# A change to a kernel

A Trainium2 kernel in Tile for eight cores. Each change is traced through the code before it is run; then its result is given, and at the end why.

## The inputs

From the reference program:

~~~python
D_MODEL = 1024
BATCH = 1
SEQ = 512
DEPTH = 2
D_MIX = D_MODEL
CHUNK = 128
A_GROUPS = 4
A_WIDTH = D_MIX // 4
A_HEAD = A_WIDTH // A_GROUPS
B_GROUPS = 4
B_WIDTH = D_MIX // 4
CONV_W = 3
C_HEADS = 4
C_WIDTH = D_MIX // 2
C_HEAD = C_WIDTH // C_HEADS
ROPE_BASE = 10000.0
D_PROJ = 2 * A_WIDTH + 3 * B_WIDTH + 4 * C_WIDTH
D_FF = 2816
MACARON = 0.5
EPS = 1e-6
kernel_name = "hybrid_gmlp_shortconv_retention_macaron"
_drawn_inputs = setup_float32
def setup_float32(seed: int = 0) -> dict:
    key = jax.random.key(0)
    ks = jax.random.split(key, 18)
    f32 = jnp.float32
    def w(k, shape, fan_in):
        return jax.random.normal(k, shape, f32) * (fan_in ** -0.5)
    def gain(k, shape):
        return 1.0 + 0.1 * jax.random.normal(k, shape, f32)
    return {
        "x": jax.random.normal(ks[0], (BATCH, SEQ, D_MODEL), f32),
        "ffn1_norm": gain(ks[1], (DEPTH, D_MODEL)),
        "ffn1_w_gate": w(ks[2], (DEPTH, D_MODEL, D_FF), D_MODEL),
        "ffn1_w_up": w(ks[3], (DEPTH, D_MODEL, D_FF), D_MODEL),
        "ffn1_w_down": w(ks[4], (DEPTH, D_FF, D_MODEL), D_FF),
        "mix_norm": gain(ks[5], (DEPTH, D_MODEL)),
        "w_in": w(ks[6], (DEPTH, D_MODEL, D_PROJ), D_MODEL),
        "gmlp_v_norm": gain(ks[7], (DEPTH, A_WIDTH)),
        "gmlp_w_s": w(ks[8], (DEPTH, A_GROUPS, CHUNK, CHUNK), CHUNK),
        "gmlp_b_s": 1.0 + 0.1 * jax.random.normal(ks[9], (DEPTH, A_GROUPS, CHUNK), f32),
        "conv_w": w(ks[10], (DEPTH, CONV_W, B_WIDTH), CONV_W),
        "ret_gn": gain(ks[11], (DEPTH, C_WIDTH)),
        "w_out": w(ks[12], (DEPTH, D_MIX, D_MODEL), D_MIX),
        "ffn2_norm": gain(ks[13], (DEPTH, D_MODEL)),
        "ffn2_w_gate": w(ks[14], (DEPTH, D_MODEL, D_FF), D_MODEL),
        "ffn2_w_up": w(ks[15], (DEPTH, D_MODEL, D_FF), D_MODEL),
        "ffn2_w_down": w(ks[16], (DEPTH, D_FF, D_MODEL), D_FF),
        "final_norm": gain(ks[17], (D_MODEL,)),
    }
def setup_float32(seed=0):
    import zlib
    import numpy as np
    out = dict(_drawn_inputs(seed))
    spreads = {}
    factors = {}
    for name, (base, spread) in spreads.items():
        noise = np.random.default_rng([zlib.crc32(name.encode()), seed]).standard_normal(out[name].shape)
        drawn = base * np.exp(spread * noise) if base else spread * noise
        out[name] = __import__('jax').numpy.asarray(drawn.astype(out[name].dtype))
    for name, factor in factors.items():
        out[name] = (out[name] * factor).astype(out[name].dtype)
    return out
def setup_inputs():
    return {k: jnp.asarray(v).astype(jnp.bfloat16) for k, v in setup_float32(0).items()}
~~~

## The kernel

This version passes the check below. Lines that stand in the diff are not repeated here, as marked.

~~~python
import math
import ml_dtypes
import numpy as np
import concourse.bass as bass
from concourse import mybir
BF = mybir.dt.bfloat16
F32 = mybir.dt.float32
ALU = mybir.AluOpType
ACT = mybir.ActivationFunctionType
SYNC = mybir.DependencyInfo(mybir.DependencyClass.Sync, mybir.DependencyReason.DATA)
NCORE = 8
S, D, FF = 512, 1024, 2816
FL = FF // NCORE
DEPTH = 2
NCH = 4
KT = D // 128
EPS = 1e-6
MT = [(0, 128), (128, 128), (256, 96)]
PW = 640
ALL8 = ("core_a", "core_b", "hbm")
def input_shard_spec():
    spec = {}
    for f in ("ffn1", "ffn2"):
        spec[f + "_w_gate"] = (None, None, ALL8)
        spec[f + "_w_up"] = (None, None, ALL8)
        spec[f + "_w_down"] = (None, ALL8, None)
    spec["w_in"] = (None, ALL8, None)
    return spec
def _const_bf16():
    ident = np.eye(128, dtype=np.float64)
    a = np.arange(16)
    sel = (np.arange(128)[:, None] % 16 == a[None, :]).astype(np.float64)
    shifts = []
    for i in range(2):
        m = np.zeros((128, 128))
        for t in range(128):
            s = t - 2 + i
            if s >= 0:
                m[s, t] = 1.0
        shifts.append(m)
    halos = []
    for i in range(2):
        m = np.zeros((128, 128))
        for t in range(128):
            s = t - 2 + i
            if s < 0:
                m[128 + s, t] = 1.0
        halos.append(m)
    half = 64
    inv = np.power(np.float32(10000.0), -np.arange(half, dtype=np.float32) / np.float32(half))
    ang = (np.arange(S, dtype=np.float32)[:, None] * inv[None, :]).astype(np.float64)
    cos = np.cos(ang).reshape(NCH, 128, half).transpose(1, 0, 2).reshape(128, NCH * half)
    sin = np.sin(ang).reshape(NCH, 128, half).transpose(1, 0, 2).reshape(128, NCH * half)
    cols = [ident, sel, 0.5 * sel, *shifts, *halos, np.ones((128, 1)), np.zeros((128, 1)), cos, sin]
    return np.ascontiguousarray(np.concatenate(cols, axis=1).astype(ml_dtypes.bfloat16))
def _const_f32():
    ident16 = np.zeros((128, 16))
    ident16[:16] = np.eye(16)
    ones = np.ones((128, 128))
    neghalf = np.full((128, 1), -0.5)
    return np.ascontiguousarray(np.concatenate([ident16, ones, neghalf], axis=1).astype(np.float32))
def _const_core():
    out = np.zeros((NCORE, 128, 132), dtype=np.float64)
    t = np.arange(128)
    for c in range(NCORE):
        h = c // 2
        lg = math.log1p(-(2.0 ** (-5.0 - h)))
        scale = 128.0 ** -0.5
        mask = (t[None, :] >= t[:, None]).astype(np.float64)
        out[c, :, 0:128] = mask * (scale * np.exp(-lg * (t + 1.0)))[:, None]
        out[c, :, 128] = scale * np.exp(lg * (127.0 - t))
        out[c, :, 129] = EPS / np.exp(2.0 * lg * (t + 1.0))
        out[c, :, 130] = np.exp(lg * 128.0)
        out[c, :, 131] = 4.0 * EPS
    return np.ascontiguousarray(out.astype(np.float32))
def kernel(tc, ins, outs):
    nc = tc.nc
    G = [list(range(NCORE))]
    pid = nc.sync.partition_id()
    hd = nc.sync.snap(pid // 2)
    odd = nc.sync.snap(pid % 2)
    pid_v = nc.vector.partition_id()
    cb_np, cf_np, cc_np = _const_bf16(), _const_f32(), _const_core()
    cb_d = nc.inline_tensor(cb_np, name="const_bf")
    cf_d = nc.inline_tensor(cf_np, name="const_f32")
    cc_d = nc.inline_tensor(cc_np, name="const_core")
    import contextlib
    with contextlib.ExitStack() as es:
        cst = es.enter_context(tc.sbuf_pool(name="cst", bufs=1))
# ... lines 90 to 98 stand in the diff
        o = 0
        ident = cb[:, 0:128]
        sel1 = cb[:, 128:144]
        selh = cb[:, 144:160]
        shift = [cb[:, 160:288], cb[:, 288:416], ident]
        halo = [cb[:, 416:544], cb[:, 544:672]]
        ones_b = cb[:, 672:673]
        cosv = cb[:, 674:674 + 256].rearrange("p (n f) -> p n f", n=NCH)
        sinv = cb[:, 930:930 + 256].rearrange("p (n f) -> p n f", n=NCH)
        ident16 = cf[0:16, 0:16]
        ones16 = cf[0:16, 16:144]
        neghalf = cf[:, 144:145]
        decay = cc[:, 0:128]
        zeta = cc[:, 128:129]
        epsc = cc[:, 129:130]
        gamc = cc[:, 130:131]
        eps4 = cc[:, 131:132]
        xs = [cst.tile([128, D], BF, name=f"xs{n}") for n in range(NCH)]
        nc.sync.dma_start(out=xs[0][:], in_=ins["x"][0, 0:128, :])
        nc.sync.dma_start(out=cb[:], in_=cb_d[:])
        nc.sync.dma_start(out=cf[:], in_=cf_d[:])
        gB = cst.tile([128, D], BF, name="gB")
        nc.sync.dma_start(out=gB[:], in_=ins["ffn1_norm"][0:1, :].to_broadcast([128, D]))
        warm = cst.tile([128, 1], F32, name="warm")
        nc.scalar.activation(warm[0:16, :], cf[0:16, 144:145], ACT.Silu)
        W = {}
        def ffn_tiles(l, f):
            W[l, f] = (
                wts.tile([128, KT, FL], BF, name=f"wg{l}{f}"),
                wts.tile([128, KT, FL], BF, name=f"wu{l}{f}"),
                wts.tile([128, 3, D], BF, name=f"wd{l}{f}"),
            )
        def ffn_loads(l, f):
            wg, wu, wd = W[l, f]
            out = []
            for nm, t in (("gate", wg), ("up", wu)):
                src = ins[f"{f}_w_{nm}"][l].rearrange("(k p) f -> p k f", p=128)
                for k in range(0, KT, 4):
                    out.append((t[:, k:k + 4, :], src[:, k:k + 4, :]))
            for j, (m0, mw) in enumerate(MT):
                out.append((wd[0:mw, j, :], ins[f"{f}_w_down"][l, m0:m0 + mw, :]))
            return out
        for l in range(DEPTH):
            for f in ("ffn1", "ffn2"):
                ffn_tiles(l, f)
        def emit_load(pair, after=None):
            d = nc.sync.dma_start(out=pair[0], in_=pair[1])
            if after is not None:
# ... lines 147 to 162 stand in the diff
            ins["mix_norm"][1], ins["ffn2_norm"][1], None,
        ]
        g8 = cst.tile([8, 6, 128], BF, name="g8")
        for i, s_ in enumerate(gsrc):
            src = ins["final_norm"][:] if s_ is None else s_
            nc.sync.dma_start(out=g8[:, i, :], in_=src.rearrange("(k p) -> k p", p=128))
        nc.sync.dma_start(out=cc[:], in_=cc_d[bass.ds(pid, 1)].rearrange("o p f -> (o p) f"))
        wraw = [None] * DEPTH
        wst = [None] * DEPTH
        win = [wts.tile([128, KT, PW], BF, name=f"win{l}") for l in range(DEPTH)]
        wout = [wts.tile([128, D], BF, name=f"wout{l}") for l in range(DEPTH)]
        wsn = [cst.tile([128, 128], BF, name=f"wsn{l}") for l in range(DEPTH)]
        wsT = [cst.tile([128, 128], BF, name=f"wsT{l}") for l in range(DEPTH)]
        bsc = [cst.tile([128, 1], BF, name=f"bsc{l}") for l in range(DEPTH)]
        bsh = [cst.tile([128, 1], F32, name=f"bsh{l}") for l in range(DEPTH)]
        vgB = [cst.tile([128, 32], BF, name=f"vgB{l}") for l in range(DEPTH)]
        cwB = [cst.tile([128, 3, 32], BF, name=f"cwB{l}") for l in range(DEPTH)]
        gnB = [cst.tile([128, 64], BF, name=f"gnB{l}") for l in range(DEPTH)]
        def mix_small_loads(l, after=None):
            def ld(o_, i_):
                emit_load((o_, i_), after)
            ld(wout[l][0:32, :], ins["w_out"][l, bass.ds(pid * 32, 32), :])
            ld(wout[l][32:64, :], ins["w_out"][l, bass.ds(pid * 32 + 256, 32), :])
            ld(wout[l][64:128, :], ins["w_out"][l, bass.ds(pid * 64 + 512, 64), :])
            ld(wsn[l][:], ins["gmlp_w_s"][l, bass.ds(hd, 1)].rearrange("o t s -> (o t) s"))
            ld(bsc[l][:], ins["gmlp_b_s"][l, bass.ds(hd, 1)].rearrange("o (t u) -> (o t) u", u=1))
            ld(vgB[l][:], ins["gmlp_v_norm"][l:l + 1, bass.ds(pid * 32, 32)].to_broadcast([128, 32]))
            ld(gnB[l][:], ins["ret_gn"][l:l + 1, bass.ds(pid * 64, 64)].to_broadcast([128, 64]))
# ... lines 191 to 197 stand in the diff
            nc.gpsimd.affine_select(
                out=wsT[l][:], in_=tmp[:], pattern=[[1, 128]], compare_op=ALU.is_ge,
                fill=0.0, base=0, channel_multiplier=-1,
            )
            nc.vector.tensor_scalar(bsh[l][:], bsc[l][:], 0.5, None, ALU.mult)
        def mix_win_load(l, after=None):
            wraw[l] = wts.tile([128, 3328], BF, name="wraw")
# ... lines 205 to 215 stand in the diff
                for s_ in range(2):
                    cp(dst[:, :, s_, :], src)
            vsrc = r[:, 2304:2816].rearrange("p (h s f) -> p h s f", s=2, f=64)
            for s_ in range(2):
                dst = t[:, :, 256 + 64 * s_:320 + 64 * s_].rearrange("p (h s) f -> p h s f", s=2)
                cp(dst[:, :, 0, :], vsrc[:, :, s_, :])
                cp(dst[:, :, 1, :], vsrc[:, :, 1 - s_, :])
            cp(t[:, :, 384:448], r[:, 2816:3328].rearrange("p (c f) -> p c f", c=8))
            cp(t[:, :, 448:480], r[:, 0:256].rearrange("p (c f) -> p c f", c=8))
            asrc = r[:, 256:512].rearrange("p (h s f) -> p h s f", s=2, f=32)
            for s_ in range(2):
                dst = t[:, :, 480 + 32 * s_:512 + 32 * s_].rearrange("p (h s) f -> p h s f", s=2)
                cp(dst[:, :, 0, :], asrc[:, :, s_, :])
                cp(dst[:, :, 1, :], asrc[:, :, 1 - s_, :])
# ... lines 230 to 235 stand in the diff
        NBLK = 3 * DEPTH
        NS = 2 * NCH * NBLK + DEPTH
        coll = es.enter_context(
            tc.collective(
                replica_groups=G,
                shared_outs=[t[:] for t in recv + xTg + fin + win],
                sems=NS,
            )
        )
        sem_i = [0]
        def exchange(out_ap, in_ap, **kw):
            s_ = coll.sems[sem_i[0]]
# ... lines 248 to 329 stand in the diff
            nc.vector.tensor_tensor(t2[:], qk[:], sn.unsqueeze(1).to_broadcast([128, 4, 64]), ALU.mult)
            rot = act.tile([128, 2, 2, 64], BF, name="rot")
            t1v = t1[:].rearrange("p (q h) f -> p q h f", h=2)
# ... lines 333 to 387 stand in the diff
            nc.vector.scalar_tensor_tensor(z2[:], th[:], 1.0, ab[:, 0:96], ALU.add, ALU.mult)
            st2 = act.tile([128, 6], F32, name="st2")
            mv2 = act.tile([128, 2], F32, name="mv2")
            nc.vector.bn_stats(st2[:], z2[:, 32:96])
            nc.vector.bn_aggr(mv2[:], st2[:])
            ve2 = act.tile([128, 1], F32, name="ve2")
            nc.vector.tensor_scalar(ve2[:], mv2[:, 1:2], 4.0 * EPS, None, ALU.add)
            ra = act.tile([128, 1], F32, name="ra")
# ... lines 396 to 422 stand in the diff
                nc.tensor.matmul(pd[:], yT[:], wout[l][:, j * 512:(j + 1) * 512], start=True, stop=True)
                if j == 0:
# ... lines 425 to 435 stand in the diff
            xr = act.tile([128, 128], F32, name=f"xres{n}")
            nc.vector.tensor_tensor(xr[:], ps[:, 0:128], xres[n][:], ALU.add)
            xres[n] = xr
            sq = act.tile([128, 128], BF, name="sq")
            nc.scalar.activation(sq[:], xr[:], ACT.Square)
# ... lines 441 to 446 stand in the diff
            ms = act.tile([16, 1], F32, name="ms2")
# ... lines 448 to 512 stand in the diff
~~~

## The check

Each version is built for the chip and then run in the instruction-level simulator with its race detector on. The run must end, and the outputs must be finite and agree with the reference within bounds. A version can fail by a data race, a semaphore race, a deadlock, NaN or inf, wrong values, a read of memory that it has not written, or a refusal by the build. The simulator fills memory that was never written with NaN and refuses most reads of bytes that still belong to an earlier tile. Tile gives a tile its slot at its first write; tiles of one tag take their slots in the order in which the code first writes them, while other ready work may be reordered; a deadlock over slots is found when the kernel is built.

## Change 1, to the kernel above

~~~diff
--- before.py
+++ after.py
@@ -90,9 +90,13 @@
         wts = es.enter_context(tc.sbuf_pool(name="wts", bufs=1))
         xch = es.enter_context(tc.sbuf_pool(name="xch", bufs=1))
         act = es.enter_context(tc.sbuf_pool(name="act", bufs=2))
-        pmm = es.enter_context(tc.psum_pool(name="pmm", bufs=4))
+        pmm = es.enter_context(tc.psum_pool(name="pmm", bufs=3))
         pdn = es.enter_context(tc.psum_pool(name="pdn", bufs=2))
-        psm = es.enter_context(tc.psum_pool(name="psm", bufs=2))
+        pss = es.enter_context(tc.psum_pool(name="pss", bufs=1))
+        pmx = es.enter_context(tc.psum_pool(name="pmx", bufs=1))
+        ptp = es.enter_context(tc.psum_pool(name="ptp", bufs=1))
+        EN = mybir.EngineType
+        es.enter_context(tc.manual_schedule(engines={EN.PE, EN.Activation, EN.DVE, EN.Pool}))
         cb = cst.tile([128, cb_np.shape[1]], BF, name="cb")
         cf = cst.tile([128, cf_np.shape[1]], F32, name="cf")
         cc = cst.tile([128, 132], F32, name="cc")
@@ -147,16 +151,15 @@
                 tc.add_manual_dep(d.ins, after.ins.name, SYNC, reason="pace")
             return d
         first = ffn_loads(0, "ffn1")
-        for p_ in first[:2]:
+        def load_x(n):
+            nc.sync.dma_start(out=xs[n][:], in_=ins["x"][0, n * 128:(n + 1) * 128, :])
+        for p_ in first[:4]:
             emit_load(p_)
-        for n in range(1, 2):
-            nc.sync.dma_start(out=xs[n][:], in_=ins["x"][0, n * 128:(n + 1) * 128, :])
-        for p_ in first[2:4]:
+        load_x(1)
+        for p_ in first[4:]:
             emit_load(p_)
         for n in range(2, NCH):
-            nc.sync.dma_start(out=xs[n][:], in_=ins["x"][0, n * 128:(n + 1) * 128, :])
-        for p_ in first[4:]:
-            emit_load(p_)
+            load_x(n)
         gT = cst.tile([128, 6, KT], BF, name="gT")
         gsrc = [
             ins["mix_norm"][0], ins["ffn2_norm"][0], ins["ffn1_norm"][1],
@@ -191,7 +194,7 @@
             for i in range(3):
                 ld(cwB[l][:, i, :], ins["conv_w"][l, i:i + 1, bass.ds(pid * 32, 32)].to_broadcast([128, 32]))
         def mix_small_prep(l):
-            pt = psm.tile([128, 128], BF, name="pt", tag="sm")
+            pt = ptp.tile([128, 128], BF, name="pt", tag="tp")
             nc.tensor.transpose(pt[:], wsn[l][:], ident)
             tmp = act.tile([128, 128], BF, name="wstmp")
             nc.scalar.mul(tmp[:], pt[:], 0.5)
@@ -205,11 +208,12 @@
             wst[l] = wts.tile([128, NCORE, PW], BF, name="wst")
             for j in range(2):
                 emit_load((wraw[l][:, j * 1664:(j + 1) * 1664], ins["w_in"][l, :, j * 1664:(j + 1) * 1664]), after)
-        def mix_win_stage(l):
+        def mix_win_stage_parts(l):
             r, t = wraw[l], wst[l]
             eng = nc.gpsimd
+            parts = []
             def cp(o_, i_):
-                eng.tensor_copy(o_, i_)
+                parts.append(lambda: eng.tensor_copy(o_, i_))
             for j, base in ((0, 1280), (128, 1792)):
                 src = r[:, base:base + 512].rearrange("p (h f) -> p h f", h=4)
                 dst = t[:, :, j:j + 128].rearrange("p (h s) f -> p h s f", s=2)
@@ -230,6 +234,7 @@
             for j in range(3):
                 cp(t[:, :, 544 + 32 * j:576 + 32 * j],
                    r[:, 512 + 256 * j:768 + 256 * j].rearrange("p (c f) -> p c f", c=8))
+            return parts
         recv = [xch.tile([128, D], BF, name=f"recv{n}") for n in range(NCH)]
         xTg = [xch.tile([128, NCORE, KT, 16], BF, name=f"xTg{n}") for n in range(NCH)]
         fin = [xch.tile([128, D], BF, name=f"fin{n}") for n in range(NCH)]
@@ -248,82 +253,153 @@
             sem_i[0] += 1
             inc = coll.remote_dma_broadcast_einops(out_ap, in_ap, remote_sem=s_, **kw)
             coll.wait_inc(s_, inc, acquire=[out_ap])
+        now = [0.0]
+        tasks = []
+        locks = set()
+        last_mm = [None]
+        def spawn(gen, ready, lock=None, prio=0):
+            tasks.append([ready, len(tasks), gen, lock])
+        def run_segment(t):
+            tasks.remove(t)
+            _, order, gen, lock = t
+            if lock is not None:
+                locks.add(lock)
+            try:
+                dur, delay, nlock = next(gen)
+            except StopIteration:
+                return
+            now[0] += dur
+            tasks.append([now[0] + delay, order, gen, nlock])
+        def drain_ready(until=None):
+            while True:
+                lim = now[0] if until is None else until
+                c = [t for t in tasks if t[0] <= lim and not (t[3] is not None and t[3] in locks)]
+                if not c:
+                    if until is not None:
+                        now[0] = max(now[0], until)
+                    return
+                t = min(c, key=lambda q: (q[0], q[1]))
+                now[0] = max(now[0], t[0])
+                run_segment(t)
+        def main(dur):
+            now[0] += dur
+            drain_ready()
         xT0 = [xch.tile([128, KT, 128], BF, name=f"xT0{n}") for n in range(NCH)]
         xres = [None] * NCH
         selown = cst.tile([128, 16], BF, name="selown")
         nc.vector.tensor_copy(selown[:], cb[:, bass.ds(pid_v * 16, 16)])
+        xready = {}
         def init_chunk(n):
             junk = act.tile([128, D], BF, name="junk")
             ss = act.tile([128, 1], F32, name="ss")
             nc.scalar.activation(junk[:], xs[n][:], ACT.Square, accum_out=ss[:])
+            xg = act.tile([128, D], BF, name="xg0")
+            nc.vector.tensor_tensor(xg[:], xs[n][:], gB[:], ALU.mult)
             ms = act.tile([128, 1], F32, name="ms")
             nc.vector.tensor_scalar(ms[:], ss[:], 1.0 / D, EPS, ALU.mult, ALU.add)
             rs = act.tile([128, 1], F32, name="rs")
             nc.gpsimd.tensor_tensor(rs[:], ms[:], neghalf, ALU.pow)
+            yield 0.0, 2.2, None
             xn = act.tile([128, D], BF, name="xn0")
-            nc.vector.scalar_tensor_tensor(xn[:], xs[n][:], rs[:], gB[:], ALU.mult, ALU.mult)
+            nc.vector.tensor_scalar(xn[:], xg[:], rs[:], None, ALU.mult)
+            yield 0.0, 0.5, None
             pt = pmm.tile([128, KT, 128], BF, name="pt0", tag="mm")
             for k in range(KT):
                 nc.tensor.transpose(pt[:, k, :], xn[:, k * 128:(k + 1) * 128], ident)
             nc.scalar.copy(xT0[n][:, 0:4, :], pt[:, 0:4, :])
             nc.vector.tensor_copy(xT0[n][:, 4:8, :], pt[:, 4:8, :])
+            yield 0.5, 0.6, None
+            xready[0, n] = now[0]
         def init_res(n):
-            pr = psm.tile([128, 128], F32, name="pr", tag="sm")
+            pr = pss.tile([128, 160], F32, name="ps", tag="ss")
             for k in range(KT):
                 nc.tensor.matmul(pr[:, k * 16:(k + 1) * 16], xs[n][:, k * 128:(k + 1) * 128], selown[:],
                                  start=True, stop=True)
             t = act.tile([128, 128], F32, name=f"xres{n}")
-            nc.vector.tensor_copy(t[:], pr[:])
+            nc.vector.tensor_copy(t[:], pr[:, 0:128])
             xres[n] = t
+            yield 0.2, 0.0, None
+        def gains():
+            pgt = ptp.tile([128, 6, KT], BF, name="pgt", tag="tp")
+            for i in range(6):
+                nc.tensor.transpose(pgt[:, i, :], g8[:, i, :], ident[0:8, 0:8])
+            nc.vector.tensor_copy(gT[:], pgt[:])
+            yield 0.2, 0.0, None
         def xT_k(b, n, k):
             if b == 0:
                 return xT0[n][:, k, :]
             return xTg[n][:, :, k, :]
+        def send_partial(b, n, ob):
+            exchange(recv[n][:], ob[:], rearrange="R (S a) f -> S (R a) f")
+            spawn(reduce_norm(b, n), now[0] + 1.5, "S")
         def ffn(b, n, l, f):
             wg, wu, wd = W[l, f]
             pg = pmm.tile([128, 3, 128], F32, name="pg", tag="mm")
+            for j, (m0, mw) in enumerate(MT):
+                for k in range(KT):
+                    last_mm[0] = nc.tensor.matmul(pg[0:mw, j, :], wg[:, k, m0:m0 + mw], xT_k(b, n, k),
+                                                  start=(k == 0), stop=(k == KT - 1))
+                if j == 2:
+                    sg = act.tile([128, 3, 128], BF, name="sg")
+                    nc.scalar.activation(sg[:, 0:2, :], pg[:, 0:2, :], ACT.Silu)
+                    nc.scalar.activation(sg[0:96, 2, :], pg[0:96, 2, :], ACT.Silu)
+                main(0.45)
             pu = pmm.tile([128, 3, 128], F32, name="pu", tag="mm")
-            mark = None
-            for t, w in ((pg, wg), (pu, wu)):
-                for j, (m0, mw) in enumerate(MT):
-                    for k in range(KT):
-                        mm = nc.tensor.matmul(t[0:mw, j, :], w[:, k, m0:m0 + mw], xT_k(b, n, k),
-                                              start=(k == 0), stop=(k == KT - 1))
-                        if mark is None:
-                            mark = mm
-            sg = act.tile([128, 3, 128], BF, name="sg")
-            nc.scalar.activation(sg[:, 0:2, :], pg[:, 0:2, :], ACT.Silu)
-            nc.scalar.activation(sg[0:96, 2, :], pg[0:96, 2, :], ACT.Silu)
+            for j, (m0, mw) in enumerate(MT):
+                for k in range(KT):
+                    last_mm[0] = nc.tensor.matmul(pu[0:mw, j, :], wu[:, k, m0:m0 + mw], xT_k(b, n, k),
+                                                  start=(k == 0), stop=(k == KT - 1))
+                if j < 2:
+                    main(0.45)
+            now[0] += 0.45
+            spawn(ffn_down(b, n, sg, pu, wd), now[0] - 1.0)
+            drain_ready()
+        def ffn_down(b, n, sg, pu, wd):
             h = act.tile([128, 3, 128], BF, name="h")
             nc.vector.tensor_tensor(h[:, 0:2, :], sg[:, 0:2, :], pu[:, 0:2, :], ALU.mult)
             nc.vector.tensor_tensor(h[0:96, 2, :], sg[0:96, 2, :], pu[0:96, 2, :], ALU.mult)
+            yield 0.0, 1.0, None
             ob = act.tile([128, D], BF, name="ob")
             for j in range(2):
                 pd = pdn.tile([128, 512], F32, name="pd", tag="dn")
                 for kk, (m0, mw) in enumerate(MT):
-                    nc.tensor.matmul(pd[:], h[0:mw, kk, :], wd[0:mw, kk, j * 512:(j + 1) * 512],
-                                     start=(kk == 0), stop=(kk == 2))
+                    last_mm[0] = nc.tensor.matmul(pd[:], h[0:mw, kk, :], wd[0:mw, kk, j * 512:(j + 1) * 512],
+                                                  start=(kk == 0), stop=(kk == 2))
                 if j == 0:
                     nc.vector.tensor_copy(ob[:, 0:512], pd[:])
                 else:
                     nc.scalar.copy(ob[:, 512:1024], pd[:])
-            exchange(recv[n][:], ob[:], rearrange="R (S a) f -> S (R a) f")
-            return mark
+            yield 1.3, 0.6, None
+            send_partial(b, n, ob)
         state = {}
         def mixer(b, n, l):
             pa = pmm.tile([128, 448], F32, name="pa", tag="mm")
+            lhs = [xTg[n][:].rearrange("p R k r -> p (R k r)").rearrange("p (r k) -> p r k", k=KT)[:, :, k]
+                   for k in range(KT)]
+            for k in range(KT):
+                last_mm[0] = nc.tensor.matmul(pa[:], lhs[k], win[l][:, k, 0:448], start=(k == 0), stop=(k == KT - 1))
+                if k % 2 == 1 and k < KT - 1:
+                    main(0.38)
+            now[0] += 0.38
+            spawn(mix_ret(b, n, l, pa), now[0] - 1.0)
+            drain_ready()
             pb = pmm.tile([128, 192], F32, name="pb", tag="mm")
-            mark = None
             for k in range(KT):
-                lhs = xTg[n][:].rearrange("p R k r -> p (R k r)").rearrange("p (r k) -> p r k", k=KT)[:, :, k]
-                mm = nc.tensor.matmul(pa[:], lhs, win[l][:, k, 0:448], start=(k == 0), stop=(k == KT - 1))
-                mark = mark or mm
-                nc.tensor.matmul(pb[:], lhs, win[l][:, k, 448:640], start=(k == 0), stop=(k == KT - 1))
+                last_mm[0] = nc.tensor.matmul(pb[:], lhs[k], win[l][:, k, 448:640], start=(k == 0), stop=(k == KT - 1))
+            now[0] += 0.64
+            spawn(mix_ab(b, n, l, pb), now[0] - 1.0)
+            drain_ready()
+        def mix_ret(b, n, l, pa):
             y = act.tile([128, 128], BF, name="y")
+            state["y", n] = y
             cs = cosv[:, n, :]
             sn = sinv[:, n, :]
             qk = act.tile([128, 4, 64], BF, name="qk")
             nc.scalar.copy(qk[:], pa[:, 0:256].rearrange("p (a f) -> p a f", f=64))
+            vb = act.tile([128, 128], BF, name="vb")
+            nc.scalar.copy(vb[:], pa[:, 256:384])
+            sgg = act.tile([128, 64], BF, name="sgg")
+            nc.scalar.activation(sgg[:], pa[:, 384:448], ACT.Silu)
             t1 = act.tile([128, 4, 64], BF, name="t1")
             t2 = act.tile([128, 4, 64], BF, name="t2")
             nc.vector.tensor_tensor(t1[:], qk[:], cs.unsqueeze(1).to_broadcast([128, 4, 64]), ALU.mult)
@@ -333,55 +409,67 @@
             t2v = t2[:].rearrange("p (q h) f -> p q h f", h=2)
             nc.vector.tensor_tensor(rot[:, :, 0, :], t1v[:, :, 0, :], t2v[:, :, 1, :], ALU.subtract)
             nc.vector.tensor_tensor(rot[:, :, 1, :], t1v[:, :, 1, :], t2v[:, :, 0, :], ALU.add)
-            pT = pmm.tile([128, 2, 128], BF, name="pT", tag="mm")
+            if n < NCH - 1:
+                vz = act.tile([128, 128], BF, name="vz")
+                nc.vector.tensor_scalar(vz[:], vb[:], zeta, None, ALU.mult)
+            sg2 = act.tile([128, 64], BF, name="sg2")
+            nc.gpsimd.tensor_tensor(sg2[:], sgg[:], gnB[l][:], ALU.mult)
+            yield 0.0, 2.3, None
+            pT = ptp.tile([128, 2, 128], BF, name="pT", tag="tp")
             for q in range(2):
                 nc.tensor.transpose(pT[:, q, :], rot[:, q, :, :], ident)
             qkT = act.tile([128, 2, 128], BF, name="qkT")
             nc.scalar.copy(qkT[:], pT[:])
-            vb = act.tile([128, 128], BF, name="vb")
-            nc.scalar.copy(vb[:], pa[:, 256:384])
-            sgg = act.tile([128, 64], BF, name="sgg")
-            nc.scalar.activation(sgg[:], pa[:, 384:448], ACT.Silu)
-            nc.gpsimd.tensor_tensor(sgg[:], sgg[:], gnB[l][:], ALU.mult)
-            psc = psm.tile([128, 128], F32, name="psc", tag="sm")
-            nc.tensor.matmul(psc[:], qkT[:, 1, :], qkT[:, 0, :], start=True, stop=True)
+            yield 0.12, 0.6, "mx"
+            mx = pmx.tile([128, 448], F32, name="mx", tag="mx")
+            state["mx", n] = mx
+            nc.tensor.matmul(mx[:, 0:128], qkT[:, 1, :], qkT[:, 0, :], start=True, stop=True)
             scm = act.tile([128, 128], BF, name="scm")
-            nc.vector.tensor_tensor(scm[:], psc[:], decay, ALU.mult)
-            pr = psm.tile([128, 128], F32, name="pret", tag="sm")
-            nc.tensor.matmul(pr[:], scm[:], vb[:], start=True, stop=(n == 0))
+            nc.vector.tensor_tensor(scm[:], mx[:, 0:128], decay, ALU.mult)
+            yield 0.06, 0.5, None
+            pr = mx[:, 128:256]
+            nc.tensor.matmul(pr, scm[:], vb[:], start=True, stop=(n == 0))
             if n > 0:
-                nc.tensor.matmul(pr[:], qkT[:, 0, :], state["bf"][:], start=False, stop=True)
+                nc.tensor.matmul(pr, qkT[:, 0, :], state["bf"][:], start=False, stop=True)
             if n < NCH - 1:
-                vz = act.tile([128, 128], BF, name="vz")
-                nc.vector.tensor_scalar(vz[:], vb[:], zeta, None, ALU.mult)
-                pk = pmm.tile([128, 128], F32, name="pk", tag="mm")
-                nc.tensor.matmul(pk[:], rot[:, 1, :, :], vz[:], start=True, stop=True)
-                sf = act.tile([128, 128], F32, name="sf")
-                if n == 0:
-                    nc.vector.tensor_copy(sf[:], pk[:])
-                else:
-                    nc.vector.scalar_tensor_tensor(sf[:], state["f"][:], gamc, pk[:], ALU.mult, ALU.add)
-                sb_ = act.tile([128, 128], BF, name="sbf")
-                nc.scalar.copy(sb_[:], sf[:])
-                state["f"], state["bf"] = sf, sb_
+                nc.tensor.matmul(mx[:, 256:384], rot[:, 1, :, :], vz[:], start=True, stop=True)
             st = act.tile([128, 6], F32, name="st")
             mv = act.tile([128, 2], F32, name="mv")
-            nc.vector.bn_stats(st[:], pr[:])
+            nc.vector.bn_stats(st[:], pr)
             nc.vector.bn_aggr(mv[:], st[:])
             ve = act.tile([128, 1], F32, name="ve")
             nc.vector.tensor_scalar(ve[:], mv[:, 1:2], epsc, None, ALU.add)
             rc = act.tile([128, 1], F32, name="rc")
             nc.gpsimd.tensor_tensor(rc[:], ve[:], neghalf, ALU.pow)
             yt = act.tile([128, 64], F32, name="yt")
-            nc.vector.scalar_tensor_tensor(yt[:], pr[:, 0:64], mv[:, 0:1], sgg[:], ALU.subtract, ALU.mult)
+            nc.vector.scalar_tensor_tensor(yt[:], mx[:, 128:192], mv[:, 0:1], sg2[:], ALU.subtract, ALU.mult)
+            if n < NCH - 1:
+                sf = act.tile([128, 128], F32, name="sf")
+                if n == 0:
+                    nc.vector.tensor_copy(sf[:], mx[:, 256:384])
+                else:
+                    nc.vector.scalar_tensor_tensor(sf[:], state["f"][:], gamc, mx[:, 256:384], ALU.mult, ALU.add)
+                sb_ = act.tile([128, 128], BF, name="sbf")
+                nc.scalar.copy(sb_[:], sf[:])
+                state["f"], state["bf"] = sf, sb_
+            yield 0.2, 1.7, None
+            nc.vector.tensor_scalar(y[:, 64:128], yt[:], rc[:], None, ALU.mult)
+            state["yc", n] = True
+            finish_mix(b, n, l)
+        def mix_ab(b, n, l, pb):
             ab = act.tile([128, 192], BF, name="ab")
             nc.scalar.copy(ab[:], pb[:])
             x2 = act.tile([128, 96], BF, name="x2")
             nc.scalar.activation(x2[:], pb[:, 0:96], ACT.Square)
+            z = act.tile([128, 32], BF, name="z")
+            nc.vector.tensor_tensor(z[:], ab[:, 128:160], ab[:, 160:192], ALU.mult)
             t3 = act.tile([128, 96], BF, name="t3")
             nc.vector.tensor_scalar(t3[:], x2[:], 0.044715, 1.0, ALU.mult, ALU.add)
             t4 = act.tile([128, 96], BF, name="t4")
             nc.vector.tensor_tensor(t4[:], t3[:], ab[:, 0:96], ALU.mult)
+            z3 = act.tile([128, 3, 32], BF, name="z3")
+            nc.vector.tensor_tensor(z3[:], z[:].unsqueeze(1).to_broadcast([128, 3, 32]), cwB[l][:], ALU.mult)
+            yield 0.0, 2.2, None
             th = act.tile([128, 96], BF, name="th")
             nc.scalar.activation(th[:], t4[:], ACT.Tanh, scale=math.sqrt(2.0 / math.pi))
             z2 = act.tile([128, 96], F32, name="z2")
@@ -396,27 +484,38 @@
             nc.gpsimd.tensor_tensor(ra[:], ve2[:], neghalf, ALU.pow)
             vn = act.tile([128, 32], F32, name="vn")
             nc.vector.scalar_tensor_tensor(vn[:], z2[:, 32:64], mv2[:, 0:1], vgB[l][:], ALU.subtract, ALU.mult)
+            yield 0.0, 1.9, None
+            while ("mx", n) not in state:
+                yield 0.0, 0.1, None
+            mx = state["mx", n]
             vnb = act.tile([128, 32], BF, name="vnb")
             nc.vector.tensor_scalar(vnb[:], vn[:], ra[:], None, ALU.mult)
-            psv = psm.tile([128, 64], F32, name="psv", tag="sm")
-            nc.tensor.matmul(psv[:, 0:32], wsT[l][:], vnb[:], start=True, stop=True)
-            z = act.tile([128, 32], BF, name="z")
-            nc.vector.tensor_tensor(z[:], ab[:, 128:160], ab[:, 160:192], ALU.mult)
-            z3 = act.tile([128, 3, 32], BF, name="z3")
-            nc.vector.tensor_tensor(z3[:], z[:].unsqueeze(1).to_broadcast([128, 3, 32]), cwB[l][:], ALU.mult)
+            nc.tensor.matmul(mx[:, 384:416], wsT[l][:], vnb[:], start=True, stop=True)
             terms = [(shift[i], z3[:, i, :]) for i in range(3)]
             if n > 0:
                 terms += [(halo[i], state["z3"][:, i, :]) for i in range(2)]
             for i, (m_, v_) in enumerate(terms):
-                nc.tensor.matmul(psv[:, 32:64], m_, v_, start=(i == 0), stop=(i == len(terms) - 1))
+                nc.tensor.matmul(mx[:, 416:448], m_, v_, start=(i == 0), stop=(i == len(terms) - 1))
             state["z3"] = z3
-            nc.vector.scalar_tensor_tensor(y[:, 0:32], psv[:, 0:32], bsh[l][:], z2[:, 0:32], ALU.add, ALU.mult)
-            nc.vector.tensor_tensor(y[:, 32:64], psv[:, 32:64], ab[:, 96:128], ALU.mult)
-            nc.vector.tensor_scalar(y[:, 64:128], yt[:], rc[:], None, ALU.mult)
-            pyT = psm.tile([128, 128], BF, name="pyT", tag="sm")
+            y = state["y", n]
+            nc.vector.scalar_tensor_tensor(y[:, 0:32], mx[:, 384:416], bsh[l][:], z2[:, 0:32], ALU.add, ALU.mult)
+            nc.vector.tensor_tensor(y[:, 32:64], mx[:, 416:448], ab[:, 96:128], ALU.mult)
+            yield 0.2, 0.3, None
+            state["yab", n] = True
+            finish_mix(b, n, l)
+        def finish_mix(b, n, l):
+            if not (state.get(("yc", n)) and state.get(("yab", n))):
+                return
+            locks.discard("mx")
+            for k_ in ("yc", "yab", "mx"):
+                del state[k_, n]
+            spawn(mix_out(b, n, l, state["y", n]), now[0] + 0.3)
+        def mix_out(b, n, l, y):
+            pyT = ptp.tile([128, 128], BF, name="pyT", tag="tp")
             nc.tensor.transpose(pyT[:], y[:], ident)
             yT = act.tile([128, 128], BF, name="yT")
             nc.vector.tensor_copy(yT[:], pyT[:])
+            yield 0.06, 0.4, None
             ob = act.tile([128, D], BF, name="ob")
             for j in range(2):
                 pd = pdn.tile([128, 512], F32, name="pd", tag="dn")
@@ -425,11 +524,11 @@
                     nc.vector.tensor_copy(ob[:, 0:512], pd[:])
                 else:
                     nc.scalar.copy(ob[:, 512:1024], pd[:])
-            exchange(recv[n][:], ob[:], rearrange="R (S a) f -> S (R a) f")
-            return mark
+            yield 0.43, 0.6, None
+            send_partial(b, n, ob)
         def reduce_norm(b, n):
             sel = sel1 if b % 3 == 1 else selh
-            ps = psm.tile([128, 160], F32, name="ps", tag="sm")
+            ps = pss.tile([128, 160], F32, name="ps", tag="ss")
             for k in range(KT):
                 nc.tensor.matmul(ps[:, k * 16:(k + 1) * 16], recv[n][:, k * 128:(k + 1) * 128], sel,
                                  start=True, stop=True)
@@ -441,6 +540,7 @@
             xg = act.tile([128, KT, 16], F32, name="xg")
             nc.gpsimd.tensor_tensor(xg[:], xr[:].rearrange("p (k r) -> p k r", r=16),
                                     gT[:, b, :].unsqueeze(2).to_broadcast([128, KT, 16]), ALU.mult)
+            yield 0.2, 0.9, None
             for k in range(KT):
                 nc.tensor.matmul(ps[0:16, 128:129], sq[:, k * 16:(k + 1) * 16], ones_b,
                                  start=(k == 0), stop=(k == KT - 1))
@@ -448,65 +548,70 @@
             nc.vector.tensor_scalar(ms[:], ps[0:16, 128:129], 1.0 / D, EPS, ALU.mult, ALU.add)
             rs = act.tile([16, 1], F32, name="rs2")
             nc.gpsimd.tensor_tensor(rs[:], ms[:], neghalf[0:16, :], ALU.pow)
+            yield 0.1, 1.2, None
             dg = act.tile([16, 16], F32, name="dg")
             nc.vector.tensor_scalar(dg[:], ident16, rs[:], None, ALU.mult)
+            yield 0.0, 0.25, None
             nc.tensor.matmul(ps[:, 144:160], ones16, dg[:], start=True, stop=True)
             xn = act.tile([128, KT, 16], BF, name="xn")
             xo = xn[:]
             if b % 3 == 0:
                 xo = xn[:].rearrange("p k r -> p (k r)").rearrange("p (r k) -> p k r", k=KT)
             nc.vector.tensor_tensor(xo, xg[:], ps[:, 144:160].unsqueeze(1).to_broadcast([128, KT, 16]), ALU.mult)
+            locks.discard("S")
             if b < NBLK - 1:
+                yield 0.05, 0.5, None
                 exchange(xTg[n][:], xn[:], repeat="R p k r -> S p R k r")
+                xready[b + 1, n] = now[0] + 1.6
                 return
+            yield 0.05, 0.3, None
             pf = pmm.tile([16, D], BF, name="pf", tag="mm")
             for k in range(KT):
                 nc.tensor.transpose(pf[:, k * 128:(k + 1) * 128], xn[:, k, :], ident)
             fo = act.tile([16, D], BF, name="fo")
             nc.scalar.copy(fo[:, 0:512], pf[:, 0:512])
             nc.vector.tensor_copy(fo[:, 512:1024], pf[:, 512:1024])
+            yield 0.4, 0.6, None
             exchange(fin[n][:], fo[:], repeat="R a f -> S (R a) f")
             nc.sync.dma_start(out=outs[0][0, n * 128:(n + 1) * 128, :], in_=fin[n][:])
-        for n in range(NCH):
-            init_chunk(n)
-        pgt = psm.tile([128, 6, KT], BF, name="pgt", tag="sm")
-        for i in range(6):
-            nc.tensor.transpose(pgt[:, i, :], g8[:, i, :], ident[0:8, 0:8])
-        nc.vector.tensor_copy(gT[:], pgt[:])
+        def win_task(l):
+            for fn in mix_win_stage_parts(l):
+                fn()
+                yield 0.0, 0.6, None
+            exchange(win[l][:], wst[l][:], rearrange="R p S c -> S p R c")
+            mix_small_prep(l)
+        def load_task(pieces, gap):
+            for p_ in pieces:
+                p_(last_mm[0])
+                yield 0.0, gap, None
         mix_win_load(0)
         mix_small_loads(0)
-        mix_win_stage(0)
         for n in range(NCH):
-            init_res(n)
-        pending = {}
-        for j, p_ in enumerate(ffn_loads(0, "ffn2")):
-            pending.setdefault(1 + j // 2, []).append(p_)
-        for j, p_ in enumerate(ffn_loads(1, "ffn1")):
-            pending.setdefault(6 + j // 2, []).append(p_)
-        for j, p_ in enumerate(ffn_loads(1, "ffn2")):
-            pending.setdefault(12 + j // 2, []).append(p_)
-        step = 0
+            spawn(init_chunk(n), [3.0, 8.5, 12.0, 13.0][n])
+        spawn(gains(), 12.0)
+        for n in range(NCH):
+            spawn(init_res(n), [7.0, 11.0, 14.5, 15.0][n])
+        spawn(win_task(0), 19.0)
+        def ld(p_):
+            return lambda mm: emit_load(p_, mm)
+        later = [ld(p_) for p_ in ffn_loads(0, "ffn2")]
+        later += [lambda mm: mix_win_load(1, mm), lambda mm: mix_small_loads(1, mm)]
+        later += [ld(p_) for p_ in ffn_loads(1, "ffn1")]
+        later += [ld(p_) for p_ in ffn_loads(1, "ffn2")]
+        spawn(load_task(later, 2.6), 22.0)
+        spawn(win_task(1), 48.0)
         for b in range(NBLK):
             l, w = divmod(b, 3)
             for n in range(NCH):
+                while (b, n) not in xready or xready[b, n] > now[0]:
+                    t_ = [t[0] for t in tasks if not (t[3] is not None and t[3] in locks)]
+                    nxt = min(t_) if t_ else now[0]
+                    if (b, n) in xready:
+                        nxt = min(nxt, xready[b, n])
+                    drain_ready(max(nxt, now[0]))
                 if w == 1:
-                    mark = mixer(b, n, l)
+                    mixer(b, n, l)
                 else:
-                    mark = ffn(b, n, l, "ffn1" if w == 0 else "ffn2")
-                for p_ in pending.get(step, []):
-                    emit_load(p_, mark)
-                if step == 0:
-                    exchange(win[0][:], wst[0][:], rearrange="R p S c -> S p R c")
-                    mix_small_prep(0)
-                if step == 4:
-                    mix_win_load(1, mark)
-                    mix_small_loads(1, mark)
-                    mix_win_stage(1)
-                if step == 7:
-                    exchange(win[1][:], wst[1][:], rearrange="R p S c -> S p R c")
-                    mix_small_prep(1)
-                if step >= 1:
-                    pb_, pn_ = divmod(step - 1, NCH)
-                    reduce_norm(pb_, pn_)
-                step += 1
-        reduce_norm(NBLK - 1, NCH - 1)
+                    ffn(b, n, l, "ffn1" if w == 0 else "ffn2")
+        while tasks:
+            drain_ready(min(t[0] for t in tasks if not (t[3] is not None and t[3] in locks)))
~~~

### Trace

1. Hunks in order.
 - Pools: `pmm` 4→3, `psm` split into `pss`, `pmx`, `ptp` of one buffer each; `manual_schedule` over PE, Activation, DVE, Pool.
 - Loads: the `xs` loads are reordered.
 - `mix_small_prep`: `pt` moves to tag "tp".
 - `mix_win_stage_parts`: returns a list of Pool copies.
 - Scheduler: `spawn`, `run_segment`, `drain_ready`, `main`, `locks`, `xready`.
 - `init_chunk`, `init_res`, `gains`, `ffn_down`, `mix_ret`, `mix_ab`, `mix_out`, `reduce_norm` become generators. `pr` of `init_res` and `ps` of `reduce_norm` share tag "ss".
 - `mx` packs scores, retention, state, gate and conv into one PSUM tile.
 - Driver: virtual start times, `win_task`, `load_task`, and a loop gated on `xready`.

2. PSUM space. 3 + 2 + 1 + 1 + 1 = 8 banks. `pt0` is 8*128*2 = 2048 B, `mx` is 448*4 = 1792 B, `ps` is 640 B. The Trainium skill's PSUM page gives 8 banks of 2 KiB per partition, so the sum fits exactly.

3. Do the closures bind late? `parts.append(lambda: eng.tensor_copy(o_, i_))` captures the arguments of one `cp` call, and `def ld(p_): return lambda mm: ...` does the same for `p_`. Each is fixed per call.

4. Do groups in `mx` damage each other? A `start=True` clears written bits over the whole bank × quadrants, not data, as the PSUM page states. The two-matmul `pr` group sits inside one segment, and so does the conv group of up to five terms, so no foreign start falls within an open sum in code order. Closed by `nc.tensor.matmul(pr, qkT[:, 0, :], state["bf"][:], start=False, stop=True)` directly following its partner.

5. New operands. `sg2` and `xg0` lie in SBUF, so the Pool product and the DVE product are legal. `yt` reads one PSUM tensor, `mx[:, 128:192]`, with `sg2` in SBUF. Nothing here to refuse.

6. Tags with one buffer. "tp" tiles are filled and drained within a single segment: `pT` then `nc.scalar.copy(qkT[:], pT[:])`, `pyT` then `yT`. "mx" is held across segments under the lock "mx", dropped in `finish_mix`. "ss" is held by `reduce_norm` across four segments under lock "S". `init_res` also takes "ss", but `spawn(init_res(n), [7.0, 11.0, 14.5, 15.0][n])` passes no lock. Can an `init_res` fall between two segments of `reduce_norm(0, 0)`? The virtual clock has to be run.

7. Clock to the first FFN. `init_chunk(0)` runs at 3.0, 5.2 and 5.7 (duration 0.5, clock 6.2) and ends at 6.8, so `xready[0,0]` = 6.8. `ffn(0,0)`: 7.25, `init_res(0)` to 7.45, 7.9, 8.35, 8.8 (`init_chunk(1)` first part, next 11.0), 9.25, 9.7. `ffn_down` first part runs, next at 10.7.

8. Waiting for chunk 1. At 10.7 the second `ffn_down` part runs, clock 12.0, next 12.6. At 12.0: `init_chunk(1)` (next 12.5), `init_res(1)` (12.2), `init_chunk(2)` (next 14.4), `gains` (12.4). At 12.5 `init_chunk(1)` transposes, clock 13.0, next 13.6. At 13.0 `send_partial` issues the exchange and does `spawn(reduce_norm(b, n), now[0] + 1.5, "S")`: ready at 14.5. `init_chunk(3)` starts at 13.0, next 15.2. `xready[0,1]` = 13.6.

9. `ffn(0,1)`. After `main(0.45)` twice the clock is 14.5. `init_chunk(2)` runs (next 15.0), `init_res(2)` (14.5, order 7) runs to 14.7, then `reduce_norm(0,0)` (14.5, order 8) runs its first segment: `ps` is written by PE, "S" is taken, clock 14.9, next at 14.9 + 0.9 = 15.8. The third `main` gives 15.35: `init_chunk(2)` transposes, clock 15.85. Candidates are now `init_res(3)` at 15.0, `init_chunk(3)` at 15.2, `reduce_norm(0,0)` at 15.8. The smallest is `init_res(3)`, whose lock is None, so it runs.

10. Does float rounding at 14.5 rescue this? If those tasks slip to the next `main`, `reduce_norm` still sorts before 15.0, and its next segment is due at least 0.2 + 0.9 after its start, past 15.0. `init_res(3)` falls between in either case.

11. Consequence. Code order on PE is: matmuls into `ps` of `reduce_norm(0,0)`; matmuls into `pr` of `init_res(3)`, a new tile of tag "ss" with `bufs=1`; later `nc.tensor.matmul(ps[0:16, 128:129], sq..., ones_b...)`. The `pr` write needs the one slot, which is free only after all accessors of `ps`, that later matmul and the `xn` product among them. `manual_schedule` names PE; taken as keeping code order there, the later matmul stands behind the `pr` matmul in the same queue. The Trainium skill says matmuls start and complete in program order, so hardware does not swap them. That is a closed cycle: a slot deadlock. The Trainium skill does not describe `manual_schedule`; if PE and DVE could still be reordered, this cycle would dissolve.

12. Is `win[0]` written before the mixer reads it? `win_task(0)` starts at 19.0 and yields `0.0, 0.6` after each part. Parts: 4 + 4 + 1 + 1 + 4 + 3 = 17, so the exchange comes no earlier than 19 + 17*0.6 = 29.2. Continuing the clock: `ffn(0,2)` starts near 18.05 and ends near 22.05 with the 1.3 of `ffn_down(0,1)` inside; `ffn(0,3)` ends near 26.4. `xready[1,0]` is about 20.55, so `mixer(1,0)` begins near 26.4 and reads `win[l][:, k, 0:448]`. The gate looks only at `xready`, never at `win`. The read precedes the only exchange into `win[0]` in code order: a second fault, a read of unwritten bytes.

13. Late loads of layer 1. `mix_win_load(1)` is the eighth entry, at about 22 + 7*2.6 = 40.2 plus drift, ahead of `spawn(win_task(1), 48.0)`. `wraw` and `wst` are reused after the 29.2 exchange has been traced. That ordering holds.

14. Other two-buffer holds. `z3` of chunk n-2 is last read in the third segment of `mix_ab(n-1)`, about 4.1 after its first, while one mixer pass adds 2.16 plus interleaved work. This could make another slot cycle; it comes later than step 9 and is not needed for the verdict.

15. Weighing. The "ss" cycle does not depend on data and is met when slots are assigned at the build; the unwritten `win[0]` read would surface in the run, or at the build if the builder looks for it. The forecast is a deadlock found at the build, with the unwritten read as the runner-up.

Verdict before the run: it deadlocks (chance of passing: 4 in 100).

### Result

The version deadlocked.

~~~text
concourse.bass_interp.DeadlockException: Deadlock detected!
Tile ps_431 (needed by I-432, InstMatmult from kernel.py::316) is waiting for a slot of tag 'ss' of pool 'pss' (bufs=1); all of that tag's slots are held by ps_416.
If the tiles on a line above must be live at the same time, raise bufs= for their tag or give some of them another tag.
Core 0, ins I-433, InstMatmult from kernel.py::316 deadlocked waiting for instruction I-432, InstMatmult from kernel.py::316 to start in instruction I-433
Core 0, ins I-434, InstMatmult from kernel.py::316 deadlocked waiting for instruction I-432, InstMatmult from kernel.py::316 to start in instruction I-434
Core 0, ins I-436, InstMatmult from kernel.py::316 deadlocked waiting for instruction I-434, InstMatmult from kernels/tile_own_d
~~~

## Trying a fix

Steps 9 to 11 found it: `ps_416` is likely the `ps` of `reduce_norm(0, 0)`, held across yields, and `ps_431` is the tile of `init_res(3)`, whose matmuls are I-432 to I-434, waiting for the one slot of 'ss'. The message is cut there. `init_res` must take lock "S"; steps 12 and 14 need ordering too.

~~~diff
--- before.py
+++ after.py
@@ -285,4 +285,8 @@
             now[0] += dur
             drain_ready()
+        def wait_for(done):
+            while not done():
+                drain_ready(min(t[0] for t in tasks if not (t[3] is not None and t[3] in locks)))
+        need = {(0, "ffn1"): 0, (0, "ffn2"): 7, (1, "ffn1"): 16, (1, "ffn2"): 23}
         xT0 = [xch.tile([128, KT, 128], BF, name=f"xT0{n}") for n in range(NCH)]
         xres = [None] * NCH
@@ -319,4 +323,5 @@
             nc.vector.tensor_copy(t[:], pr[:, 0:128])
             xres[n] = t
+            locks.discard("S")
             yield 0.2, 0.0, None
         def gains():
@@ -334,4 +339,5 @@
             spawn(reduce_norm(b, n), now[0] + 1.5, "S")
         def ffn(b, n, l, f):
+            wait_for(lambda: state.get("loads", 0) >= need[l, f])
             wg, wu, wd = W[l, f]
             pg = pmm.tile([128, 3, 128], F32, name="pg", tag="mm")
@@ -374,4 +380,5 @@
         state = {}
         def mixer(b, n, l):
+            wait_for(lambda: ("win", l) in state)
             pa = pmm.tile([128, 448], F32, name="pa", tag="mm")
             lhs = [xTg[n][:].rearrange("p R k r -> p (R k r)").rearrange("p (r k) -> p r k", k=KT)[:, :, k]
@@ -382,4 +389,5 @@
                     main(0.38)
             now[0] += 0.38
+            wait_for(lambda: n == 0 or state.get("mixed") == (b, n - 1))
             spawn(mix_ret(b, n, l, pa), now[0] - 1.0)
             drain_ready()
@@ -508,4 +516,5 @@
                 return
             locks.discard("mx")
+            state["mixed"] = (b, n)
             for k_ in ("yc", "yab", "mx"):
                 del state[k_, n]
@@ -581,7 +590,9 @@
             exchange(win[l][:], wst[l][:], rearrange="R p S c -> S p R c")
             mix_small_prep(l)
+            state["win", l] = True
         def load_task(pieces, gap):
             for p_ in pieces:
                 p_(last_mm[0])
+                state["loads"] = state.get("loads", 0) + 1
                 yield 0.0, gap, None
         mix_win_load(0)
@@ -591,5 +602,5 @@
         spawn(gains(), 12.0)
         for n in range(NCH):
-            spawn(init_res(n), [7.0, 11.0, 14.5, 15.0][n])
+            spawn(init_res(n), [7.0, 11.0, 14.5, 15.0][n], "S")
         spawn(win_task(0), 19.0)
         def ld(p_):
~~~

Lock "S" keeps `init_res(3)` out of an open `reduce_norm`. The mixer is traced only after the exchange into `win`, and each FFN only after its loads. One chunk at a time passes `mix_ret` and `mix_ab`, so at most two `z3`, `vb` or `rot` tiles are live. No tile is added. The remaining risks are a cycle elsewhere among the two-buffer tags, the left-out lines, and SBUF space that the deadlock hid. Chance of passing: 77 in 100.

The patched version passed the check.

The pass confirms that the patched lines build and run in the simulator; the patched version was not run on a chip. Lock "S" cures the slot cycle. The cause's "is the tile of `init_res(3)`" is false: the numbering points to `init_res(2)`, and only I-432 waits for the slot. The "mixed" gate adds more order than shown to be needed and gives up overlap between chunks. No run tested any gate alone.

## Why change 1 failed

The rule behind the message: a one-buffer slot is free only after the last access of the tile that holds it. `reduce_norm` keeps its "ss" tile past a `yield`, so with one buffer no other "ss" tile may be traced in between on the held PE order. Lock "S" on `init_res` ensures that; a second buffer or a new tag would need a PSUM bank, and step 2 shows that none is left. In the original kernel tag "sm" had two buffers, and every `init_res` was traced whole before any `reduce_norm`.

On a chip. The build stops while the instructions are being ordered, so no program exists and nothing reaches a chip.

The trace in hindsight. Step 6 raised the deciding question, an unlocked `init_res` on "ss"; step 11 closed the cycle.

Step 9 is false at "`init_res(2)` (14.5, order 7) runs to 14.7, then `reduce_norm(0,0)`". In doubles the clock after two `main` calls is 14.499999999999996, while `reduce_norm` is ready at 14.499999999999998 and `init_res(2)` at 14.5. Both run at the next `main`, near 14.95, with `reduce_norm` first (next segment near 16.05), then `init_res(2)`.

So `init_res(2)` already closes the cycle. The hunk header of the fix places line 316 of the message in `init_res`, at its `nc.tensor.matmul`. If tiles and instructions share one counter, 416 to 430 are exactly the first segment of `reduce_norm`: one tile, eight matmuls, three tile-and-instruction pairs. The blocked tile is then that of the next task run. Step 10's claim about `init_res(3)` still holds.

The result settles step 11's doubt: code order was kept under `manual_schedule`. Step 12's unwritten `win[0]` read recounts correctly (17 parts, 29.2 at the earliest against about 26.4), but no run showed it. The patched version traces the mixer only after that exchange. Step 14 stays open for the failing version; the patched version excludes it, because the "mixed" gate lets one chunk at a time through `mix_ab`. Step 13 followed only the loads for `win` of layer 1. The FFN weights that `load_task` issues had no gate either; the "loads" count supplies one.

To carry over. When a kernel is split into interleaved generators under a manual schedule, check, for every one-buffer tag that a task holds across a `yield`, that no other tile of the tag can be traced before the holder's last access. A lock taken by every allocator is one way; a fixed order, another buffer or another tag are others. Do not rely on equal floating-point ready times to fix the order.
